# A change to a kernel

A Trainium2 kernel in Tile for eight cores. Each change is traced through the code before it is run; then its result is given, and at the end why.

## The inputs

From the reference program:

~~~python
D_MODEL = 1024
BATCH = 1
SEQ = 256
DEPTH = 2
N_META = 16
HG_HEADS = 8
HG_DK = 128
HG_DV = D_MODEL // HG_HEADS
HG_DIM_K = HG_HEADS * HG_DK
HG_DIM_V = HG_HEADS * HG_DV
CHUNK = 16
PAD_FRONT = (-N_META) % CHUNK
CONV_DIM = D_MODEL
CONV_WIDTH = 31
D_FF = 2816
N_EXPERTS = 8
TOP_K = 2
D_FF_EXPERT = 3584
N_DENSE = (DEPTH + 1) // 2
N_MOE = DEPTH // 2
DN_ALPHA = (2 * DEPTH) ** 0.25
DN_BETA = (8 * DEPTH) ** -0.25
LN_EPS = 1e-5
RMS_EPS = 1e-6
OFF_Q = 0
OFF_F = OFF_Q + HG_DIM_K
OFF_I = OFF_F + HG_DIM_K
OFF_OG = OFF_I + HG_DIM_V
OFF_CV = OFF_OG + HG_DIM_V
OFF_CG = OFF_CV + CONV_DIM
OFF_GA = OFF_CG + CONV_DIM
OFF_GB = OFF_GA + D_MODEL
IN_COLS = OFF_GB + D_MODEL
kernel_name = "hgrn2_conformer_gated_moe_deepnorm"
~~~

The reference program's inputs, by name, type and shape, before any split over the cores:

~~~text
x: bfloat16 [1, 256, 1024]
meta_tokens: bfloat16 [16, 1024]
ln_in_g: bfloat16 [1024]
ln_in_b: bfloat16 [1024]
w_in: bfloat16 [2, 1024, 8192]
lower_bounds: bfloat16 [2, 1024]
hg_norm_g: bfloat16 [2, 1024]
w_hg_out: bfloat16 [2, 1024, 1024]
conv_w: bfloat16 [2, 31, 1024]
conv_b: bfloat16 [2, 1024]
conv_ln_g: bfloat16 [2, 1024]
conv_ln_b: bfloat16 [2, 1024]
w_conv_out: bfloat16 [2, 1024, 1024]
w_out: bfloat16 [2, 1024, 1024]
ln1_g: bfloat16 [2, 1024]
ln1_b: bfloat16 [2, 1024]
ffn_w_gate: bfloat16 [1, 1024, 2816]
ffn_w_up: bfloat16 [1, 1024, 2816]
ffn_w_down: bfloat16 [1, 2816, 1024]
moe_router: bfloat16 [1, 1024, 8]
moe_w_gate: bfloat16 [1, 8, 1024, 3584]
moe_w_up: bfloat16 [1, 8, 1024, 3584]
moe_w_down: bfloat16 [1, 8, 3584, 1024]
ln2_g: bfloat16 [2, 1024]
ln2_b: bfloat16 [2, 1024]
~~~

## The kernel

This version passes the check below. Parts that the changes do not touch are left out, as marked.

~~~python
from concourse import mybir
import concourse.bass as bass
import numpy as np
import ml_dtypes
BF = mybir.dt.bfloat16
F32 = mybir.dt.float32
F16 = mybir.dt.float16
I32 = mybir.dt.int32
ALU = mybir.AluOpType
AF = mybir.ActivationFunctionType
AX = mybir.AxisListType
G8 = [list(range(8))]
T = 272
TP = 288
ALPHA = 4.0 ** 0.25
LN_EPS = 1e-5
RMS_EPS = 1e-6
def input_shard_spec():
    A = ("core_a", "core_b", "hbm")
    return {
        "lower_bounds": (None, A),
        "hg_norm_g": (None, A),
# ... lines 23 to 36 left out
def _consts(nc):
# ... lines 38 to 45 left out
    mm = np.tile(m, (4, 1, 1))
# ... lines 47 to 62 left out
    iota = np.tile(np.arange(512, dtype=np.float16)[None], (128, 1))
    ci = nc.inline_tensor(iota, name="ciota")
    return cb, pack.shape[1], ci
def kernel(tc, ins, outs):
    nc = tc.nc
    out = outs[0]
    PE, V, S, P, SY = nc.tensor, nc.vector, nc.scalar, nc.gpsimd, nc.sync
# ... lines 70 to 72 left out
    def dep(ins_from, ins_to):
        tc.add_manual_dep(ins_from.ins, ins_to.ins.name, mybir.DependencyInfo(mybir.DependencyClass.Sync, mybir.DependencyReason.DATA), reason="pace")
    def bcast(outs_ins):
        with tc.collective(replica_groups=G8, shared_outs=[o for o, _, _, _ in outs_ins], sems=len(outs_ins)) as cc:
            for i, (o, x, kind, pat) in enumerate(outs_ins):
                cc.remote_dma_broadcast_einops(o, x, remote_sem=cc.sems[i], **{kind: pat})
            for i, (o, x, kind, pat) in enumerate(outs_ins):
                cc.wait_inc(cc.sems[i], 16, acquire=[o])
    OFF_A, OFF_B, OFF_C = 0, 39936, 39936 + 22528
    EXP = 22528
    W_TOTAL = OFF_C + 3 * EXP
    wpool_cm = tc.sbuf_pool(name="wp", bufs=1)
    wp = wpool_cm.__enter__()
    cp_cm = tc.sbuf_pool(name="cp", bufs=1)
    cp = cp_cm.__enter__()
    def wt(name, shape, off):
        return wp.tile(shape, BF, name=name, offset=off)
# ... lines 90 to 98 left out
    MOE = {}
    def moe_tiles():
        offs = {
            0: (OFF_C, OFF_C + 7168, OFF_C + 14336),
            1: (OFF_C + EXP, OFF_C + EXP + 7168, OFF_C + EXP + 14336),
            2: (OFF_C + 2 * EXP, OFF_C + 2 * EXP + 7168, OFF_C + 2 * EXP + 14336),
            3: (OFF_A, OFF_A + 7168, OFF_A + 14336),
            4: (OFF_A + 22528, OFF_A + 22528 + 7168, OFF_B),
        }
        offs[5] = (OFF_B + 8192, OFF_B + 15360, offs[0][2])
        offs[6] = (offs[0][0], offs[0][1], offs[1][2])
        offs[7] = (offs[1][0], offs[1][1], offs[2][2])
        return offs
    moffs = moe_tiles()
    def load_win(l, g):
        return SY.dma_start(
            out=win[l][g][:],
            in_=ins["w_in"][l].rearrange("(k p) (g c) -> p k g c", p=128, g=8)[:, :, g, bass.ds(pid_sp * 128, 128)],
        )
    def load_sq(l, w, name):
        return SY.dma_start(out=w[l][:], in_=ins[name][l].rearrange("(k p) c -> p k c", p=128))
    lay_cm = tc.sbuf_pool(name="lay", bufs=1)
    sb = lay_cm.__enter__()
    pp_cm = tc.psum_pool(name="pp", bufs=1)
    pp = pp_cm.__enter__()
    def bank(tag, bufs, dt=F32):
        return pp.tile([128, 512] if dt == F32 else [128, 1024], dt, name=tag, tag=tag, bufs=bufs)
    def pj(dt=F32):
        return bank("pj", 3, dt)
    def ps(dt=F32):
        return bank("ms", 2, dt)
    xt = [wt(f"xt{i}", [128, 1024], OFF_C + 2 * EXP + 2048 * i) for i in range(3)]
    cbt = cp.tile([128, ncb], BF, name="cbt")
    o = 0
    def take(n):
        nonlocal o
        r = (o, o + n)
        o += n
        return r
    r_id, r_one, r_o128, r_tri, r_hi, r_lo, r_mask, r_blk, r_oc = [take(n) for n in (128, 128, 128, 128, 128, 128, 480, 4, 4)]
    ident = cbt[:, r_id[0]:r_id[1]]
    ones = cbt[:, r_one[0]:r_one[1]]
    o128 = cbt[:, r_o128[0]:r_o128[1]]
    triu = cbt[:, r_tri[0]:r_tri[1]]
    ahi = cbt[:, r_hi[0]:r_hi[1]]
# ... lines 144 to 146 left out
    onescol = cbt[:, r_oc[0]:r_oc[1]]
    SY.dma_start(out=xt[1][:], in_=ins["x"][0, 0:128, :])
    S.dma_start(out=xt[2][:], in_=ins["x"][0, 128:256, :])
    SY.dma_start(out=xt[0][0:16, :], in_=ins["meta_tokens"][:, :])
    S.dma_start(out=cbt[:], in_=cb[:, :])
    vec = cp.tile([128, 128], BF, name="vec")
    lvec = cp.tile([128, 128], BF, name="lvec")
    V.memset(vec[:], 0.0)
    V.memset(lvec[:], 0.0)
    r = 0
    for nm, n in (("ln_in_g", 8), ("ln_in_b", 8), ("ln1_g", 16), ("ln1_b", 16), ("ln2_g", 16), ("ln2_b", 16)):
        src = ins[nm][:].rearrange("(k p) -> k p", p=128) if n == 8 else ins[nm][:, :].rearrange("l (k p) -> (l k) p", p=128)
        S.dma_start(out=lvec[r:r + n, :], in_=src)
        r += n
    for nm, r0, n in (("lower_bounds", 0, 2), ("hg_norm_g", 2, 2), ("conv_b", 66, 2), ("conv_ln_g", 68, 2), ("conv_ln_b", 70, 2)):
        S.dma_start(out=vec[r0:r0 + n, :], in_=ins[nm][:, :])
    S.dma_start(out=vec[4:66, :], in_=ins["conv_w"][:, :, :].rearrange("l w c -> (l w) c"))
    for g in (1, 0, 5, 4, 2, 3, 6, 7):
        load_win(0, g)
    iota = cp.tile([128, 512], F16, name="iota")
    wr = cp.tile([128, 8, 8], BF, name="wr")
    lng = cp.tile([128, 2, 128], BF, name="lng")
    gob = cp.tile([2, 2, 128], BF, name="gob")
    mhalf = cp.tile([128, 4], F32, name="mhalf")
    V.memset(mhalf[:], -0.5)
    hT = sb.tile([128, 8, TP], BF, name="hT")
    P.memset(hT[:], 0.0)
    Yb = [sb.tile([128, 2, TP], BF, name=f"Y{i}") for i in range(9)]
    F0 = sb.tile([128, TP], F32, name="F0")
    P.memset(Yb[0][:], 0.0)
    P.memset(F0[:], 1.0)
    vt = sb.tile([128, 3, 128], BF, name="vt")
    P.memset(vt[:], 0.0)
    att8 = sb.tile([128, 256], BF, name="att8")
    att00 = sb.tile([128, 32], BF, name="att00")
    att56 = sb.tile([128, 2, 128], BF, name="att56")
# ... lines 183 to 185 left out
    ub = sb.tile([128, 302], BF, name="ub")
    P.memset(ub[:], 0.0)
    x1p = sb.tile([128, TP], BF, name="x1p")
    P.memset(x1p[:], 0.0)
    yp = sb.tile([128, TP], BF, name="yp")
    P.memset(yp[:], 0.0)
    VT = cp.tile([128, 72], F32, name="VT")
    LT = cp.tile([128, 80], F32, name="LT")
    p1 = ps(BF)
    PE.transpose(p1[:, 0:128], lvec[:], ident)
    V.tensor_copy(LT[:], p1[:, 0:80])
    p2 = ps(BF)
    PE.transpose(p2[:, 0:128], vec[:], ident)
    V.tensor_copy(VT[:], p2[:, 0:72])
    lbt = cp.tile([128, 8], F32, name="lbt")
    V.memset(lbt[:, 0:1], 0.0)
    V.tensor_tensor(lbt[:, 2:3], VT[:, 1:2], VT[:, 0:1], ALU.subtract)
    S.activation(lbt[:, 3:4], lbt[:, 2:3], AF.Tanh, scale=0.5)
    V.tensor_scalar(lbt[:, 1:2], lbt[:, 3:4], 0.5, 0.5, ALU.mult, ALU.add)
    lbA = cp.tile([128, 2], F32, name="lbA")
    lbB = cp.tile([128, 2], F32, name="lbB")
    lbC = cp.tile([128, 2], F32, name="lbC")
    V.tensor_scalar(lbA[:], lbt[:, 0:2], 0.5, -0.5, ALU.mult, ALU.add)
    V.tensor_scalar(lbB[:], lbt[:, 0:2], -0.5, 0.5, ALU.mult, ALU.add)
    V.tensor_scalar(lbC[:], lbt[:, 0:2], 0.5, 0.5, ALU.mult, ALU.add)
    for i, (n, c0) in enumerate(((16, 15), (128, 31), (128, 159))):
        st = sb.tile([128, 2, 6], F32, name=f"bst{i}")
        V.bn_stats(st[0:n, 0, :], xt[i][0:n, 0:512])
        V.bn_stats(st[0:n, 1, :], xt[i][0:n, 512:1024])
        mv = sb.tile([128, 4], F32, name=f"mv{i}")
        V.bn_aggr(mv[0:n, 0:2], st[0:n, :, :].rearrange("p a b -> p (a b)"))
        V.tensor_scalar(mv[0:n, 2:3], mv[0:n, 1:2], LN_EPS, None, ALU.add)
        P.tensor_tensor(mv[0:n, 3:4], mv[0:n, 2:3], mhalf[0:n, 0:1], ALU.pow)
        xn = sb.tile([128, 1024], BF, name=f"xn{i}", tag="ev", bufs=3)
        V.tensor_scalar(xn[0:n, :], xt[i][0:n, :], mv[0:n, 0:1], mv[0:n, 3:4], ALU.subtract, ALU.mult)
        pt = pj(BF)
        for k in range(8):
            PE.transpose(pt[:, k * 128:k * 128 + n], xn[0:n, k * 128:(k + 1) * 128], ident[0:n, 0:n])
        for k in range(8):
            if k % 2:
                S.activation(hT[:, k, c0:c0 + n], pt[:, k * 128:k * 128 + n], AF.Identity, scale=LT[:, k:k + 1], bias=LT[:, 8 + k:9 + k])
            else:
                V.tensor_scalar(hT[:, k, c0:c0 + n], pt[:, k * 128:k * 128 + n], LT[:, k:k + 1], LT[:, 8 + k:9 + k], ALU.mult, ALU.add)
    gbx = []
    for j, (gc, bc) in enumerate(((16, 32), (48, 64))):
        t = cp.tile([128, 8, 2], BF, name=f"gbx{j}")
# ... lines 232 to 234 left out
    gown = cp.tile([128, 4], F32, name="gown")
    V.tensor_copy(gown[:, 0:1], LT[:, 16:24][:, bass.ds(pid_v, 1)])
    V.tensor_copy(gown[:, 1:2], LT[:, 48:56][:, bass.ds(pid_v, 1)])
    V.tensor_scalar(gown[:, 2:4], gown[:, 0:2], 0.5, None, ALU.mult)
    diag = [None, None]
    def build_diag(l):
        d = sb.tile([128, 31, 128], BF, name=f"diag{l}", tag="diag")
        for j in range(31):
            P.tensor_scalar(d[:, j, :], ident, VT[:, 4 + 31 * l + j:5 + 31 * l + j], 0.5, ALU.mult, ALU.mult)
        diag[l] = d
    build_diag(0)
    BLK = ((0, 128), (32, 160), (160, 288))
    CB = ((0, 32), (32, 160), (160, 288))
    def tokstats(x288, name):
        sq = sb.tile([128, TP], BF, name=f"sq{name}", tag="sq", bufs=2)
        S.activation(sq[:], x288, AF.Square)
        p = ps()
        for b, (a, z) in enumerate(BLK):
            PE.matmul(p[:, b:b + 1], x288[:, a:z], onescol[:, 1:2], start=True, stop=True)
        for b, (a, z) in enumerate(BLK):
            PE.matmul(p[:, 3 + b:4 + b], sq[:, a:z], onescol[:, 1:2], start=True, stop=True)
        st = sb.tile([128, 6], F32, name=f"st{name}", tag="st", bufs=2)
        V.tensor_copy(st[:], p[:, 0:6])
        return st
    def coef(sg, name):
        s = sb.tile([128, 6], F32, name=f"s{name}", tag="cfs", bufs=2)
        V.tensor_reduce(s[:], sg[:].rearrange("p r f -> p f r"), AX.X, ALU.add)
        nmu = sb.tile([128, 3], F32, name=f"nmu{name}", tag="cfm", bufs=2)
        V.tensor_scalar(nmu[:], s[:, 0:3], -1.0, None, ALU.mult)
        v = sb.tile([128, 3], F32, name=f"v{name}", tag="cfv", bufs=2)
        V.tensor_tensor(v[:], nmu[:], s[:, 0:3], ALU.mult)
        V.tensor_tensor(v[:], v[:], s[:, 3:6], ALU.add)
        V.tensor_scalar(v[:], v[:], 0.0, LN_EPS, ALU.max, ALU.add)
        rstd = sb.tile([128, 3], F32, name=f"rstd{name}", tag="cfr", bufs=2)
        P.tensor_tensor(rstd[:], v[:], mhalf[:, 0:3], ALU.pow)
        return nmu, v, rstd
    def diagmm(p, col, name):
        dg = sb.tile([128, TP], BF, name=f"dg{name}", tag="dg", bufs=2)
        for b, (a, z) in enumerate(CB):
            V.tensor_scalar(dg[:, a:z], ident[:, 0:z - a], col[:, b:b + 1], None, ALU.mult)
            PE.matmul(p[:, a:z], ones, dg[:, a:z], start=True, stop=True)
    def ln_aux(sg, name):
        nmu, v, rstd = coef(sg, name)
        pR = ps()
        diagmm(pR, rstd, name)
        ms = sb.tile([128, 3, 2], BF, name=f"ms{name}", tag="cfms", bufs=2)
        V.tensor_copy(ms[:, :, 0], nmu[:])
        V.tensor_tensor(ms[:, :, 1], v[:], rstd[:], ALU.mult)
        pM = ps()
        for b, (a, z) in enumerate(CB):
            PE.matmul(pM[0:2, a:z], ms[:, b, :], ident[:, 0:z - a], start=True, stop=True)
        rs = sb.tile([128, TP], F32, name=f"rs{name}", tag="rs")
        V.tensor_copy(rs[:], pR[:, 0:TP])
        rows = sb.tile([2, TP], BF, name=f"rows{name}", tag="rows")
        S.activation(rows[:], pM[0:2, 0:TP], AF.Copy)
        return rs, rows, rstd
    def rank_rows(parts, gb, dst):
        for w, c, n in parts:
            p = ps()
            for k in range(8):
                PE.matmul(p[0:2, 0:n], gb[:, k, :], w[:, k, 0:n], start=(k == 0), stop=(k == 7))
            S.activation(dst[0:2, c:c + n], p[0:2, 0:n], AF.Copy)
    def own_res(src, lnx, j, name, want):
        p = ps()
        rs, rows, _ = lnx
        PE.matmul(p[:, 0:T], gob[0:2, j, :], rows[0:2, 15:15 + T], start=True, stop=True)
        t = sb.tile([128, T], F32, name=f"own{name}", tag="own")
        V.tensor_tensor(t[:], src, p[:, 0:T], ALU.add)
        V.tensor_tensor(t[:], t[:], rs[:, 15:15 + T], ALU.mult)
        return t
    def layer_mix(l, aux, emit):
        def main(g, stop):
            p = pj()
            for k in range(8):
                PE.matmul(p[:, 0:T], win[l][g][:, k, :], hT[:, k, 15:15 + T], start=(k == 0), stop=(stop and k == 7))
            return p
        lnx = None
        plain = aux is None
        def rank(p, g):
            if not plain:
                PE.matmul(p[:, 0:T], rk1[0:2, g * 128:g * 128 + 128], lnx[1][0:2, 15:15 + T], start=False, stop=True)
        def zev(p, nm):
            if plain:
                return p[:, 0:T]
            z = sb.tile([128, T], BF, name=f"z{nm}{l}", tag="z", bufs=3)
            V.tensor_tensor(z[:], p[:, 0:T], lnx[0][:, 15:15 + T], ALU.mult)
            return z[:]
# ... lines 322 to 329 left out
        th = sb.tile([128, T], F32, name=f"th{l}", tag="th")
# ... lines 331 to 334 left out
        tg = sb.tile([128, T], BF, name=f"tg{l}", tag="tg")
# ... lines 336 to 339 left out
        hres = sb.tile([128, T], F32, name=f"hres{l}", tag="hres")
        hown = sb.tile([128, T], BF, name=f"hown{l}", tag="hown")
# ... lines 342 to 344 left out
        pc = ps()
        def conv(a, z):
            for j in range(a, z):
                PE.matmul(pc[:, 0:T], diag[l][:, j, :], ub[:, j:j + T], start=(j == 0), stop=(j == 30))
        ad = bank("ad", 1)
        tots = [F0]
        for lv in range(5):
            B = 1 << lv
# ... lines 353 to 355 left out
            tt = sb.tile([128, n // 2], F32, name=f"tot{l}_{lv}", tag=f"tot{lv}")
# ... lines 357 to 364 left out
        def level(lv):
            Y = Yb[lv]
            for j in range(9):
                if j == 0:
                    d = ad[0:32, 320 + 32 * lv:352 + 32 * lv]
                else:
                    a, jj = (j - 1) // 4, (j - 1) % 4
                    d = ad[32 * jj:32 * jj + 32, lv * 64 + a * 32:lv * 64 + a * 32 + 32]
                PE.matmul(d, Y[:, 1, 32 * j:32 * j + 32], Y[:, 0, 32 * j:32 * j + 32], start=True, stop=True)
        conv(0, 12)
        level(0)
        conv(12, 18)
        level(1)
        conv(18, 24)
        level(2)
        conv(24, 31)
        level(3)
        S.activation(yp[:, 15:15 + T], pc[:, 0:T], AF.Identity, bias=VT[:, 66 + l:67 + l])
        pvt = pj()
        for i, (c, z) in enumerate(CB):
            n = z - c
            for k in range(8):
                PE.matmul(pvt[0:n, i * 128:i * 128 + 128], hT[:, k, c:z], win[l][2][:, k, :], start=(k == 0), stop=(plain and k == 7))
            if not plain:
                PE.matmul(pvt[0:n, i * 128:i * 128 + 128], lnx[1][0:2, c:z], rk1[0:2, 256:384], start=False, stop=True)
            if plain:
                S.activation(vt[0:n, i, :], pvt[0:n, i * 128:i * 128 + 128], AF.Copy)
            else:
                S.activation(vt[0:n, i, :], pvt[0:n, i * 128:i * 128 + 128], AF.Copy, scale=lnx[2][0:n, i:i + 1])
        level(4)
        st = tokstats(yp[:], f"c{l}")
        Y5, Y6, Y7, Y8 = Yb[5], Yb[6], Yb[7], Yb[8]
        t5 = tots[5]
        t6 = sb.tile([128, 4], F32, name=f"t6{l}", tag="t6")
        t7 = sb.tile([128, 2], F32, name=f"t7{l}", tag="t7")
        t5v = t5[:, 1:9].rearrange("p (n h) -> p n h", h=2)
        t6v = t6[:].rearrange("p (n h) -> p n h", h=2)
        def upd(Y, Yn, B, tot, kk=True):
            n = 256 // B
            tv = tot.rearrange("p (n h) -> p n h", h=2)
            Yv = Y[:, :, 32:288].rearrange("p s (n h b) -> p s n h b", h=2, b=B)
            Ynv = Yn[:, :, 32:288].rearrange("p s (n h b) -> p s n h b", h=2, b=B)
            if kk:
                V.tensor_tensor(Ynv[:, 1, :, 0], Yv[:, 1, :, 0], tv[:, :, 1:2].to_broadcast([128, n // 2, B]), ALU.mult)
                S.activation(Ynv[:, 1, :, 1], Yv[:, 1, :, 1], AF.Copy)
            V.tensor_tensor(Ynv[:, 0, :, 1], Yv[:, 0, :, 1], tv[:, :, 0:1].to_broadcast([128, n // 2, B]), ALU.mult)
            S.activation(Ynv[:, 0, :, 0], Yv[:, 0, :, 0], AF.Copy)
        ab = bank("ab", 1)
        V.tensor_tensor(t6[:], t5v[:, :, 0], t5v[:, :, 1], ALU.mult)
# ... lines 414 to 417 left out
        sgc = sb.tile([128, 8, 6], F32, name=f"sgc{l}", tag="sgc")
        evc = sb.tile([128, 8, T], BF, name=f"evc{l}", tag="ev", bufs=3)
        evo = sb.tile([128, 8, T], BF, name=f"evo{l}", tag="ev", bufs=3)
        with tc.collective(replica_groups=G8, shared_outs=[sgc[:], evc[:], evo[:]], sems=3) as cc:
            cc.remote_dma_broadcast_einops(sgc[:], st[:], remote_sem=cc.sems[0], repeat="R p f -> S p R f")
            emit("conv", None)
            for a in range(2):
                for jj in (0, 2):
                    j = 1 + 4 * a + jj
                    PE.matmul(ab[32 * jj:32 * jj + 32, 32 * a:32 * a + 32], Y5[:, 1, 32 * j:32 * j + 32], Y5[:, 0, 32 * j + 32:32 * j + 64], start=True, stop=True)
            for a in range(2):
                c = 32 + 128 * a
                PE.matmul(ab[0:64, 64 + 64 * a:128 + 64 * a], Y6[:, 1, c:c + 64], Y6[:, 0, c + 64:c + 128], start=True, stop=True)
            adm = sb.tile([128, 320], BF, name=f"adm{l}", tag="adm")
            V.tensor_tensor(adm[:], ad[:, 0:320], mask[:, 0:320], ALU.mult)
            adc = sb.tile([128, 64], F32, name=f"adc{l}", tag="adc")
            V.tensor_reduce(adc[:], adm[:].rearrange("p (l x) -> p x l", l=5), AX.X, ALU.add)
            attD = sb.tile([128, 2, 4, 32], BF, name=f"attD{l}", tag="attD")
# ... lines 436 to 441 left out
            adm0 = sb.tile([32, 160], BF, name=f"adm0{l}", tag="adm0")
            V.tensor_tensor(adm0[:], ad[0:32, 320:480], mask[0:32, 320:480], ALU.mult)
            adc0 = sb.tile([32, 32], F32, name=f"adc0{l}", tag="adc0")
# ... lines 445 to 448 left out
            og = sb.tile([128, T], BF, name=f"og{l}", tag="og")
            S.activation(og[:], zev(pog, "o"), AF.Silu)
            V.tensor_scalar(og[:], og[:], VT[:, 2 + l:3 + l], None, ALU.mult)
            PE.matmul(ab[:, 192:320], Y7[:, 1, 32:160], Y7[:, 0, 160:288], start=True, stop=True)
            ac = ps()
            PE.matmul(ac[0:32, 0:256], Y5[:, 1, 0:32], Y8[:, 0, 32:288], start=True, stop=True)
            S.activation(att56[0:32, :, 32:64], ab[0:32, 0:64].rearrange("p (a q) -> p a q", a=2), AF.Copy)
            S.activation(att56[64:96, :, 96:128], ab[64:96, 0:64].rearrange("p (a q) -> p a q", a=2), AF.Copy)
            S.activation(att56[0:64, :, 64:128], ab[0:64, 64:192].rearrange("p (a q) -> p a q", a=2), AF.Copy)
            att7 = sb.tile([128, 128], BF, name=f"att7{l}", tag="att7")
            S.activation(att7[:], ab[:, 192:320], AF.Copy)
            S.activation(att8[0:32, :], ac[0:32, 0:256], AF.Copy)
            po = bank("po", 1)
            mm = [
                (po[:, 32:288], vt[:, 0, :], att8[:]),
                (po[:, 0:32], vt[:, 0, :], att00[:]),
                (po[:, 32:160], vt[:, 1, :], att56[:, 0, :]),
                (po[:, 160:288], vt[:, 2, :], att56[:, 1, :]),
                (po[:, 160:288], vt[:, 1, :], att7[:]),
                (po[:, 32:160], vt[:, 1, :], attD[:, 0].rearrange("p a b -> p (a b)")),
                (po[:, 160:288], vt[:, 2, :], attD[:, 1].rearrange("p a b -> p (a b)")),
            ]
            for i, (d, a, b) in enumerate(mm):
                PE.matmul(d, a, b, start=(i == 0), stop=(i == len(mm) - 1), skip_group_check=True)
            osq = sb.tile([128, TP], BF, name=f"osq{l}", tag="osq")
            S.activation(osq[:], po[:, 0:TP], AF.Square)
            pr = ps()
            for b, (a, z) in enumerate(BLK):
                PE.matmul(pr[:, b:b + 1], osq[:, a:z], o128[:, 0:1], start=True, stop=True)
            rv = sb.tile([128, 3], F32, name=f"rv{l}", tag="rv")
            V.tensor_scalar(rv[:], pr[:, 0:3], RMS_EPS, None, ALU.add)
            rr = sb.tile([128, 3], F32, name=f"rr{l}", tag="rr")
            P.tensor_tensor(rr[:], rv[:], mhalf[:, 0:3], ALU.pow)
            pog2 = sb.tile([128, T], BF, name=f"pg2{l}", tag="pg2")
            V.tensor_tensor(pog2[:], po[:, 16:288], og[:], ALU.mult)
            pga = main(6, plain)
            rank(pga, 6)
            pgb = main(7, plain)
# ... lines 487 to 489 left out
            nmr = sb.tile([128, 3], F32, name=f"nmr{l}", tag="nmr")
            pR, pN = ps(), ps()
            diagmm(pR, rstd, f"cr{l}")
            V.tensor_tensor(nmr[:], nmu[:], rstd[:], ALU.mult)
            diagmm(pN, nmr, f"cn{l}")
            yn = sb.tile([128, T], F32, name=f"yn{l}", tag="yn")
            V.tensor_tensor(yn[:], yp[:, 15:15 + T], pR[:, 15:15 + T], ALU.mult)
            V.tensor_tensor(yn[:], yn[:], pN[:, 15:15 + T], ALU.add)
            oyc = sb.tile([128, T], BF, name=f"oyc{l}", tag="oyc")
            S.activation(oyc[:], yn[:], AF.Silu, scale=VT[:, 68 + l:69 + l], bias=VT[:, 70 + l:71 + l])
            cc.remote_dma_broadcast_einops(evc[:], oyc[:], remote_sem=cc.sems[1], repeat="R p f -> S p R f")
            pRo = ps()
            diagmm(pRo, rr, f"rr{l}")
            oyo = sb.tile([128, T], BF, name=f"oyo{l}", tag="oyo")
            i_o = V.tensor_tensor(oyo[:], pog2[:], pRo[:, 16:288], ALU.mult)
            cc.remote_dma_broadcast_einops(evo[:], oyo[:], remote_sem=cc.sems[2], repeat="R p f -> S p R f")
            emit("o", i_o)
            tga = sb.tile([128, T], BF, name=f"tga{l}", tag="tga")
            S.activation(tga[:], zev(pga, "a"), AF.Tanh, scale=0.5)
            tgb = sb.tile([128, T], BF, name=f"tgb{l}", tag="tgb")
            S.activation(tgb[:], zev(pgb, "b"), AF.Tanh, scale=0.5)
            cc.wait_inc(cc.sems[1], 16, acquire=[evc[:]])
            cc.wait_inc(cc.sems[2], 16, acquire=[evo[:]])
# ... lines 513 to 517 left out
        if plain:
            hresg = sb.tile([128, T], F32, name=f"hresg{l}", tag="hresg")
            V.tensor_scalar(hresg[:], hres[:], gown[:, 0:1], None, ALU.mult)
        pyc, py = pj(), pj()
# ... lines 522 to 525 left out
        mx = sb.tile([128, T], BF, name=f"mx{l}", tag="mx")
        mx2 = sb.tile([128, T], BF, name=f"mxb{l}", tag="mxb")
        V.scalar_tensor_tensor(mx2[:], tgb[:], 1.0, pyc[:, 0:T], ALU.add, ALU.mult)
        V.scalar_tensor_tensor(mx[:], tga[:], 1.0, py[:, 0:T], ALU.add, ALU.mult)
        mix = sb.tile([128, T], BF, name=f"mix{l}", tag="mix")
        i_m = V.tensor_tensor(mix[:], mx[:], mx2[:], ALU.add)
        ev2 = sb.tile([128, 8, T], BF, name=f"ev2{l}", tag="ev", bufs=3)
# ... lines 533 to 538 left out
        if plain:
            xg = sb.tile([128, T], BF, name=f"xg{l}", tag="xg")
# ... lines 541 to 544 left out
    def gather_x(xg, st, name):
        sg = sb.tile([128, 8, 6], F32, name=f"sg{name}", tag="sg")
        bcast([(hT[:, :, 15:15 + T], xg[:], "repeat", "R p f -> S p R f"), (sg[:], st[:], "repeat", "R p f -> S p R f")])
        return sg
    def chain(anchor, fns):
        first = True
        for f in fns:
            i = f()
            if first and anchor is not None:
                dep(anchor, i)
            first = False
    def sl_ffn(w, name, a, z):
        return lambda: SY.dma_start(out=w[:, a:z, :], in_=ins[name][0].rearrange("(k p) f -> p k f", p=128)[:, a:z, :])
    moe_t = {}
    def moe_parts(e):
        og_, ou_, od_ = moffs[e]
        def gu(key, off, src, a, z):
            def f():
                if (key, e) not in moe_t:
                    moe_t[(key, e)] = wt(f"m{key}{e}", [128, 8, 448], off)
                t = moe_t[(key, e)]
                return SY.dma_start(out=t[:, a:z, :], in_=ins[src][0, e].rearrange("(k p) f -> p k f", p=128)[:, a:z, :])
            return f
        def d1():
            moe_t[("d", e)] = wt(f"md{e}", [128, 4, 1024], od_)
            V.memset(moe_t[("d", e)][0:64, 3, :], 0.0)
            return SY.dma_start(out=moe_t[("d", e)][:, 0:2, :], in_=ins["moe_w_down"][0, e, 0:256].rearrange("(b p) d -> p b d", p=128))
        def d2():
            SY.dma_start(out=moe_t[("d", e)][:, 2, :], in_=ins["moe_w_down"][0, e, 256:384])
            i = SY.dma_start(out=moe_t[("d", e)][64:128, 3, :], in_=ins["moe_w_down"][0, e, 384:448])
            MOE[e] = (moe_t[("g", e)], moe_t[("u", e)], moe_t[("d", e)])
            return i
        G = [gu("g", og_, "moe_w_gate", 0, 4), gu("g", og_, "moe_w_gate", 4, 8)]
        U = [gu("u", ou_, "moe_w_up", 0, 4), gu("u", ou_, "moe_w_up", 4, 8)]
        return G, U, [d1, d2]
    MP = [moe_parts(e) for e in range(8)]
    L0rest = [lambda: load_sq(0, wcv, "w_conv_out"), lambda: load_sq(0, whg, "w_hg_out"), lambda: load_sq(0, wou, "w_out")]
    FF = [sl_ffn(fg, "ffn_w_gate", 0, 4), sl_ffn(fg, "ffn_w_gate", 4, 8), sl_ffn(fu, "ffn_w_up", 0, 4), sl_ffn(fu, "ffn_w_up", 4, 8)]
    def fd1():
        return SY.dma_start(out=fd[:, 0:2, :], in_=ins["ffn_w_down"][0, 0:256].rearrange("(b p) d -> p b d", p=128))
    def fd2():
        return SY.dma_start(out=fd[0:96, 2, :], in_=ins["ffn_w_down"][0, 256:352])
    W1 = [(lambda g=g: load_win(1, g)) for g in (1, 0, 5, 4, 2, 3, 6, 7)]
    W1 += [lambda: load_sq(1, wcv, "w_conv_out"), lambda: load_sq(1, whg, "w_hg_out"), lambda: load_sq(1, wou, "w_out")]
    def gobl():
        for j, (a, b) in enumerate((("ln1_g", "ln1_b"), ("ln2_g", "ln2_b"))):
            SY.dma_start(out=gob[0:1, j, :], in_=ins[a][0:1, bass.ds(pid_sp * 128, 128)])
            i = SY.dma_start(out=gob[1:2, j, :], in_=ins[b][0:1, bass.ds(pid_sp * 128, 128)])
        return i
    chain(None, L0rest)
    def emit0(k, i):
        if k == "conv":
            chain(i, [gobl] + FF[0:2])
        elif k == "o":
            chain(i, FF[2:4])
        elif k == "mix":
            chain(i, [fd1, fd2])
        elif k == "x1":
            chain(i, W1[0:6])
    _, _, x1, xg = layer_mix(0, None, emit0)
    st1 = tokstats(x1p[:], "l0")
    sg1 = gather_x(xg, st1, "a0")
    build_diag(1)
    rkf = sb.tile([2, 704], BF, name="rkf", tag="rk")
    rank_rows([(fg, 0, 352), (fu, 352, 352)], gbx[0], rkf)
    FB = ((0, 128), (128, 128), (256, 96))
    act = sb.tile([128, 3, T], BF, name="fact")
    fp = {}
    def fmain(w, wi, b):
        c, n = FB[b]
        p = pj()
        for k in range(8):
            PE.matmul(p[0:n, 0:T], w[:, k, c:c + n], hT[:, k, 15:15 + T], start=(k == 0), stop=False)
        fp[(wi, b)] = p
    def frank(wi, b):
        c, n = FB[b]
        PE.matmul(fp[(wi, b)][0:n, 0:T], rkf[0:2, wi * 352 + c:wi * 352 + c + n], lnf[1][0:2, 15:15 + T], start=False, stop=True)
    def fev(b):
        c, n = FB[b]
        zg = sb.tile([128, T], BF, name=f"zg{b}", tag="z", bufs=3)
        V.tensor_tensor(zg[0:n, :], fp[(0, b)][0:n, 0:T], lnf[0][0:n, 15:15 + T], ALU.mult)
        sgl = sb.tile([128, T], BF, name=f"sgl{b}", tag="sgl", bufs=2)
        S.activation(sgl[0:n, :], zg[0:n, :], AF.Silu)
        V.tensor_tensor(act[0:n, b, :], sgl[0:n, :], fp[(1, b)][0:n, 0:T], ALU.mult)
    fmain(fg, 0, 0)
    fmain(fu, 1, 0)
    fmain(fg, 0, 1)
    lnf = ln_aux(sg1, "a0")
    frank(0, 0)
    frank(1, 0)
    frank(0, 1)
    fev(0)
# ... lines 637 to 645 left out
    h1res = sb.tile([128, T], F32, name="h1res", tag="hres")
    V.tensor_scalar(h1res[:], hfull[:], ALPHA, None, ALU.mult)
    h1resg = sb.tile([128, T], F32, name="h1resg", tag="hresg")
    V.tensor_scalar(h1resg[:], h1res[:], gown[:, 1:2], None, ALU.mult)
    rsg = sb.tile([128, T], F32, name="rsg")
    V.tensor_scalar(rsg[:], lnf[0][:, 15:15 + T], gown[:, 1:2], None, ALU.mult)
    part = sb.tile([128, 8, T], BF, name="part", tag="ev", bufs=3)
    for m in range(8):
        pd = pj()
        for b, n in enumerate((128, 128, 96)):
            PE.matmul(pd[:, 0:T], fd[0:n, b, m * 128:m * 128 + 128], act[0:n, b, :], start=(b == 0), stop=(b == 2))
        if m % 2:
            i_p = S.activation(part[:, m, :], pd[:, 0:T], AF.Copy)
        else:
            V.tensor_copy(part[:, m, :], pd[:, 0:T])
    chain(i_p, W1[6:9])
    rp = sb.tile([128, 8, T], BF, name="rp", tag="ev", bufs=3)
    bcast([(rp[:], part[:], "rearrange", "R p S f -> S p R f")])
    px = pj()
    for r in range(8):
        PE.matmul(px[:, 0:T], ident, rp[:, r, :], start=(r == 0), stop=(r == 7))
    t2 = sb.tile([128, T], F32, name="t2", tag="own")
    V.tensor_tensor(t2[:], px[:, 0:T], rsg[:], ALU.mult)
    xg2 = sb.tile([128, T], BF, name="xg2", tag="xg")
    i_x2 = V.tensor_tensor(xg2[:], t2[:], h1resg[:], ALU.add)
    chain(i_x2, W1[9:11])
    t3 = sb.tile([128, T], F32, name="t3", tag="own2")
    V.tensor_tensor(t3[:], px[:, 0:T], lnf[0][:, 15:15 + T], ALU.mult)
    V.tensor_tensor(x1p[:, 15:15 + T], t3[:], h1res[:], ALU.add)
    st2 = tokstats(x1p[:], "l0b")
    sg2 = gather_x(xg2, st2, "b0")
    rk1 = sb.tile([2, 1024], BF, name="rk1", tag="rk")
    rank_rows([(win[1][g], g * 128, 128) for g in range(8)], gbx[1], rk1)
    def emit1(k, i):
        if k == "conv":
            S.dma_start(out=iota[:], in_=ci[:, :])
            S.dma_start(out=wr[:], in_=ins["moe_router"][0].rearrange("(k p) e -> p k e", p=128))
            SY.dma_start(out=lng[:, 0, :], in_=ins["ln1_g"][1:2, bass.ds(pid_sp * 128, 128)].partition_broadcast(128))
            SY.dma_start(out=lng[:, 1, :], in_=ins["ln1_b"][1:2, bass.ds(pid_sp * 128, 128)].partition_broadcast(128))
            chain(i, MP[0][0] + MP[0][1])
        elif k == "o":
            chain(i, MP[0][2] + MP[1][0])
        elif k == "mix":
            chain(i, MP[1][1] + MP[1][2])
    hown, ev2, x1, _ = layer_mix(1, lambda: ln_aux(sg2, "b0"), emit1)
    for e in (2, 3, 4):
        for q in MP[e]:
            chain(None, q)
    chain(None, MP[5][0] + MP[5][1])
    wrg = cp.tile([128, 8, 10], BF, name="wrg")
    wrb = cp.tile([128, 8, 8], BF, name="wrb")
    P.memset(wrg[:], 1.0)
    for k in range(8):
        V.tensor_scalar(wrg[:, k, 0:8], wr[:, k, :], LT[:, 24 + k:25 + k], None, ALU.mult)
        V.tensor_scalar(wrb[:, k, :], wr[:, k, :], LT[:, 40 + k:41 + k], None, ALU.mult)
    pGB = ps()
    for k in range(8):
        PE.matmul(pGB[:, 0:8], ones, wrg[:, k, 0:8], start=(k == 0), stop=(k == 7))
    for k in range(8):
        PE.matmul(pGB[:, 8:16], ones, wrb[:, k, :], start=(k == 0), stop=(k == 7))
    GB = cp.tile([128, 16], F32, name="GB")
    V.tensor_copy(GB[:], pGB[:, 0:16])
    wrown = cp.tile([128, 10], BF, name="wrown")
    V.tensor_copy(wrown[:], wrg[:, bass.ds(pid_v, 1), :].rearrange("p a e -> p (a e)"))
    ptm = ps()
    for i in range(2):
        c = 16 + 128 * i
        for r in range(8):
            PE.matmul(ptm[:, i * 128:i * 128 + 128], ev2[:, r, c:c + 128], wou[1][:, r, :], start=(r == 0), stop=False)
        for n_, q in enumerate((ahi, ahi, alo, alo)):
            PE.matmul(ptm[:, i * 128:i * 128 + 128], hown[:, c:c + 128], q, start=False, stop=(n_ == 3))
    x1m = cp.tile([128, 2, 128], BF, name="x1m")
    S.activation(x1m[:].rearrange("p a b -> p (a b)"), ptm[:, 0:256], AF.Copy, scale=0.5)
    x1sq = sb.tile([128, T], BF, name="x1sq", tag="sq2")
    S.activation(x1sq[:], x1[:], AF.Square)
    plg = ps()
    for i in range(2):
        c = 16 + 128 * i
        PE.matmul(plg[:, 10 * i:10 * i + 9], x1[:, c:c + 128], wrown[:, 0:9], start=True, stop=True)
        PE.matmul(plg[:, 10 * i + 9:10 * i + 10], x1sq[:, c:c + 128], wrown[:, 9:10], start=True, stop=True)
    lgp = cp.tile([128, 20], F32, name="lgp")
    V.tensor_copy(lgp[:], plg[:, 0:20])
    pp_cm.__exit__(None, None, None)
    lay_cm.__exit__(None, None, None)
    mp_cm = tc.sbuf_pool(name="moe", bufs=1)
    mp = mp_cm.__enter__()
    pq_cm = tc.psum_pool(name="pq", bufs=1)
    pq = pq_cm.__enter__()
    def qs(dt=F32):
        return pq.tile([128, 512] if dt == F32 else [128, 1024], dt, name="qs", tag="qs", bufs=4)
    evm = mp.tile([128, 8, 2, 128], BF, name="evm", tag="tB")
    evl = mp.tile([128, 8, 20], F32, name="evl")
    bcast([(evl[:], lgp[:], "repeat", "R p f -> S p R f"), (evm[:], x1m[:], "repeat", "R p a f -> S p R a f")])
    lsum = mp.tile([128, 20], F32, name="lsum")
    V.tensor_reduce(lsum[:], evl[:].rearrange("p r f -> p f r"), AX.X, ALU.add)
    lv = lsum[:].rearrange("p (i f) -> p i f", i=2)
    mu = mp.tile([128, 2], F32, name="mu")
    V.tensor_scalar(mu[:], lv[:, :, 8], 1 / 1024.0, None, ALU.mult)
    mu2 = mp.tile([128, 2], F32, name="mu2")
    V.tensor_tensor(mu2[:], mu[:], mu[:], ALU.mult)
    rstd = mp.tile([128, 2], F32, name="rstd")
    V.scalar_tensor_tensor(rstd[:], lv[:, :, 9], 1 / 1024.0, mu2[:], ALU.mult, ALU.subtract)
    V.tensor_scalar(rstd[:], rstd[:], 0.0, LN_EPS, ALU.max, ALU.add)
    P.tensor_tensor(rstd[:], rstd[:], mhalf[:, 0:2], ALU.pow)
    lg = mp.tile([128, 2, 8], F32, name="lg")
    tmp = mp.tile([128, 2, 8], F32, name="tmp")
    top = mp.tile([128, 2, 8], F32, name="top")
    sm = mp.tile([128, 2, 8], BF, name="sm")
    s1 = mp.tile([128, 2, 8], F32, name="s1")
    w12 = mp.tile([128, 2, 2], F32, name="w12")
# ... lines 756 to 762 left out
    df = mp.tile([128, 2], F32, name="df")
    V.tensor_tensor(df[:], top[:, :, 0], top[:, :, 1], ALU.subtract)
    S.activation(df[:], df[:], AF.Tanh, scale=0.5)
    V.tensor_scalar(w12[:, :, 0], df[:], 0.5, 0.5, ALU.mult, ALU.add)
    V.tensor_scalar(w12[:, :, 1], df[:], -0.5, 0.5, ALU.mult, ALU.add)
    pr = qs()
# ... lines 769 to 773 left out
    cn = mp.tile([128, 24], F32, name="cn")
    V.tensor_copy(cn[:], pr[:, 0:24])
    zz = mp.tile([128, 8], F32, name="zz")
    V.memset(zz[:], 1.0)
    cum = mp.tile([128, 8], F32, name="cum")
    V.tensor_tensor_scan(cum[:], zz[:], cn[:, 16:24], 0.0, ALU.mult, ALU.add)
    strt = mp.tile([128, 8], F32, name="strt")
    V.tensor_tensor(strt[:], cum[:], cn[:, 16:24], ALU.subtract)
    reg = mp.tile([1, 16], I32, name="reg")
    V.tensor_scalar(reg[:, 0:8], cn[0:1, 16:24], 1.0, None, ALU.max)
    V.tensor_copy(reg[:, 8:16], strt[0:1, :])
    pos = mp.tile([128, 2, 8], F32, name="pos")
    pp12 = mp.tile([128, 2, 2], F32, name="pp12")
    xn = mp.tile([128, 2, 1024], BF, name="xnm", tag="tC")
    S3 = mp.tile([128, 3, 2, 512], BF, name="S3", tag="tD")
# ... lines 789 to 801 left out
    Xs = mp.tile([128, 8, 768], BF, name="Xs", tag="tA")
# ... lines 803 to 811 left out
    SgT = mp.tile([128, 4, 256], BF, name="SgT")
# ... lines 813 to 819 left out
    res = mp.tile([128, 2, 128], F32, name="res")
# ... lines 821 to 827 left out
    yT = mp.tile([128, 8, 768], BF, name="yT")
    sgb = [mp.tile([128, 256], F32, name=f"sgb{i}") for i in range(2)]
    acts = [mp.tile([128, 4, 256], BF, name=f"acts{i}", tag=f"acts{i}") for i in range(2)]
    pgu = [pq.tile([128, 512], F32, name=f"pgu{i}") for i in range(2)]
    pdn = [pq.tile([128, 512], F32, name=f"pdn{i}") for i in range(2)]
# ... lines 833 to 838 left out
    for e in range(8):
# ... lines 840 to 844 left out
        xe = mp.tile([128, 8, 256], BF, name=f"xe{e}", tag="xe", bufs=2)
# ... lines 846 to 881 left out
    ry = mp.tile([128, 8, 512], BF, name="ry", tag="tA")
# ... lines 883 to 887 left out
    ysum = mp.tile([128, 4, 128], BF, name="ysum")
# ... lines 889 to 893 left out
    x2m = mp.tile([128, 2, 128], BF, name="x2m")
    V.scalar_tensor_tensor(x2m[:].rearrange("p a b -> p (a b)"), res[:].rearrange("p a b -> p (a b)"), ALPHA, pf[:, 0:256], ALU.mult, ALU.add)
    evf = mp.tile([128, 8, 2, 128], BF, name="evf", tag="tC")
    bcast([(evf[:], x2m[:], "repeat", "R p a f -> S p R a f")])
    xfa = mp.tile([128, 2, 8, 128], BF, name="xfa", tag="tB")
    g2 = mp.tile([128, 2, 1024], BF, name="g2", tag="tD")
    SY.dma_start(out=g2[:, 0, :], in_=ins["ln2_g"][1:2, :].partition_broadcast(128))
    SY.dma_start(out=g2[:, 1, :], in_=ins["ln2_b"][1:2, :].partition_broadcast(128))
    for i in range(2):
        xf = xfa[:, i]
        st = mp.tile([128, 2, 6], F32, name=f"fst{i}")
        V.tensor_copy(xf, evf[:, :, i, :])
        V.bn_stats(st[:, 0, :], xf[:, 0:4].rearrange("p a b -> p (a b)"))
        V.bn_stats(st[:, 1, :], xf[:, 4:8].rearrange("p a b -> p (a b)"))
        mv = mp.tile([128, 4], F32, name=f"fmv{i}")
        V.bn_aggr(mv[:, 0:2], st[:].rearrange("p a b -> p (a b)"))
        V.tensor_scalar(mv[:, 2:3], mv[:, 1:2], LN_EPS, None, ALU.add)
        P.tensor_tensor(mv[:, 3:4], mv[:, 2:3], mhalf[:, 0:1], ALU.pow)
        yo = mp.tile([128, 1024], BF, name=f"yo{i}", tag=f"acts{i}")
        V.tensor_scalar(yo[:], xf.rearrange("p a b -> p (a b)"), mv[:, 0:1], mv[:, 3:4], ALU.subtract, ALU.mult)
        V.tensor_tensor(yo[:], yo[:], g2[:, 0, :], ALU.mult)
        V.tensor_tensor(yo[:], yo[:], g2[:, 1, :], ALU.add)
        SY.dma_start(out=out[0, i * 128:i * 128 + 128, :], in_=yo[:])
    pq_cm.__exit__(None, None, None)
    mp_cm.__exit__(None, None, None)
    cp_cm.__exit__(None, None, None)
    wpool_cm.__exit__(None, None, None)
~~~

## The check

Each version is built for the chip and then run in the instruction-level simulator with its race detector on. The run must end, and the outputs must be finite and agree with the reference within bounds. A version can fail by a data race, a semaphore race, a deadlock, NaN or inf, wrong values, a read of memory that it has not written, or a refusal by the build. The simulator fills memory that was never written with NaN and refuses most reads of bytes that still belong to an earlier tile. Tile gives a tile its slot at its first write; tiles of one tag take their slots in the order in which the code first writes them, while other ready work may be reordered; a deadlock over slots is found when the kernel is built. The race detector takes semaphore waits and drains, with what follows from them, as order. Queue order serves between TensorE's matmuls and transposes, except in the row-tile case below; on another engine it does not order a compute instruction's write after an earlier compute instruction's read, whatever the distance. It also counts as data races, when nothing orders them, two engines on one PSUM bank and 32-partition quadrant, reads included; two matmuls from different row tiles of one tiling mode into one bank and quadrant; and two Pool instructions in which different Q7 cores both read or both write the same 16 partitions, the cores being counted from each operand's start partition. A wait on an engine's compute instruction covers its earlier compute instructions. Most reads of SBUF or PSUM bytes last written under another tensor's name are refused, padding included.

## Change 1, to the kernel above

~~~diff
--- before.py
+++ after.py
@@ -156,11 +156,11 @@
     r = 0
     for nm, n in (("ln_in_g", 8), ("ln_in_b", 8), ("ln1_g", 16), ("ln1_b", 16), ("ln2_g", 16), ("ln2_b", 16)):
         src = ins[nm][:].rearrange("(k p) -> k p", p=128) if n == 8 else ins[nm][:, :].rearrange("l (k p) -> (l k) p", p=128)
-        S.dma_start(out=lvec[r:r + n, :], in_=src)
+        P.dma_start(out=lvec[r:r + n, :], in_=src)
         r += n
     for nm, r0, n in (("lower_bounds", 0, 2), ("hg_norm_g", 2, 2), ("conv_b", 66, 2), ("conv_ln_g", 68, 2), ("conv_ln_b", 70, 2)):
-        S.dma_start(out=vec[r0:r0 + n, :], in_=ins[nm][:, :])
-    S.dma_start(out=vec[4:66, :], in_=ins["conv_w"][:, :, :].rearrange("l w c -> (l w) c"))
+        P.dma_start(out=vec[r0:r0 + n, :], in_=ins[nm][:, :])
+    P.dma_start(out=vec[4:66, :], in_=ins["conv_w"][:, :, :].rearrange("l w c -> (l w) c"))
     for g in (1, 0, 5, 4, 2, 3, 6, 7):
         load_win(0, g)
     iota = cp.tile([128, 512], F16, name="iota")
@@ -191,6 +191,8 @@
     P.memset(yp[:], 0.0)
     VT = cp.tile([128, 72], F32, name="VT")
     LT = cp.tile([128, 80], F32, name="LT")
+    man_cm = tc.manual_schedule(engines={mybir.EngineType.Pool, mybir.EngineType.SP})
+    man_cm.__enter__()
     p1 = ps(BF)
     PE.transpose(p1[:, 0:128], lvec[:], ident)
     V.tensor_copy(LT[:], p1[:, 0:80])
@@ -208,6 +210,19 @@
     V.tensor_scalar(lbA[:], lbt[:, 0:2], 0.5, -0.5, ALU.mult, ALU.add)
     V.tensor_scalar(lbB[:], lbt[:, 0:2], -0.5, 0.5, ALU.mult, ALU.add)
     V.tensor_scalar(lbC[:], lbt[:, 0:2], 0.5, 0.5, ALU.mult, ALU.add)
+    diag = [None, None]
+    VTh = cp.tile([128, 62], F32, name="VTh")
+    V.tensor_scalar(VTh[:], VT[:, 4:66], 0.5, None, ALU.mult)
+    def build_diag(l, npool):
+        d = sb.tile([128, 31, 128], BF, name=f"diag{l}", tag="diag")
+        for j in range(31):
+            c = VTh[:, 31 * l + j:31 * l + j + 1]
+            if j < npool:
+                P.tensor_scalar(d[:, j, :], ident, c, None, ALU.mult)
+            else:
+                S.activation(d[:, j, :], ident, AF.Copy, scale=c)
+        diag[l] = d
+    build_diag(0, 16)
     for i, (n, c0) in enumerate(((16, 15), (128, 31), (128, 159))):
         st = sb.tile([128, 2, 6], F32, name=f"bst{i}")
         V.bn_stats(st[0:n, 0, :], xt[i][0:n, 0:512])
@@ -236,13 +251,6 @@
     V.tensor_copy(gown[:, 0:1], LT[:, 16:24][:, bass.ds(pid_v, 1)])
     V.tensor_copy(gown[:, 1:2], LT[:, 48:56][:, bass.ds(pid_v, 1)])
     V.tensor_scalar(gown[:, 2:4], gown[:, 0:2], 0.5, None, ALU.mult)
-    diag = [None, None]
-    def build_diag(l):
-        d = sb.tile([128, 31, 128], BF, name=f"diag{l}", tag="diag")
-        for j in range(31):
-            P.tensor_scalar(d[:, j, :], ident, VT[:, 4 + 31 * l + j:5 + 31 * l + j], 0.5, ALU.mult, ALU.mult)
-        diag[l] = d
-    build_diag(0)
     BLK = ((0, 128), (32, 160), (160, 288))
     CB = ((0, 32), (32, 160), (160, 288))
     def tokstats(x288, name):
@@ -254,8 +262,8 @@
         for b, (a, z) in enumerate(BLK):
             PE.matmul(p[:, 3 + b:4 + b], sq[:, a:z], onescol[:, 1:2], start=True, stop=True)
         st = sb.tile([128, 6], F32, name=f"st{name}", tag="st", bufs=2)
-        V.tensor_copy(st[:], p[:, 0:6])
-        return st
+        i = V.tensor_copy(st[:], p[:, 0:6])
+        return st, i
     def coef(sg, name):
         s = sb.tile([128, 6], F32, name=f"s{name}", tag="cfs", bufs=2)
         V.tensor_reduce(s[:], sg[:].rearrange("p r f -> p f r"), AX.X, ALU.add)
@@ -392,7 +400,7 @@
             else:
                 S.activation(vt[0:n, i, :], pvt[0:n, i * 128:i * 128 + 128], AF.Copy, scale=lnx[2][0:n, i:i + 1])
         level(4)
-        st = tokstats(yp[:], f"c{l}")
+        st, i_st = tokstats(yp[:], f"c{l}")
         Y5, Y6, Y7, Y8 = Yb[5], Yb[6], Yb[7], Yb[8]
         t5 = tots[5]
         t6 = sb.tile([128, 4], F32, name=f"t6{l}", tag="t6")
@@ -420,7 +428,7 @@
         evo = sb.tile([128, 8, T], BF, name=f"evo{l}", tag="ev", bufs=3)
         with tc.collective(replica_groups=G8, shared_outs=[sgc[:], evc[:], evo[:]], sems=3) as cc:
             cc.remote_dma_broadcast_einops(sgc[:], st[:], remote_sem=cc.sems[0], repeat="R p f -> S p R f")
-            emit("conv", None)
+            emit("conv", i_st)
             for a in range(2):
                 for jj in (0, 2):
                     j = 1 + 4 * a + jj
@@ -470,17 +478,6 @@
             ]
             for i, (d, a, b) in enumerate(mm):
                 PE.matmul(d, a, b, start=(i == 0), stop=(i == len(mm) - 1), skip_group_check=True)
-            osq = sb.tile([128, TP], BF, name=f"osq{l}", tag="osq")
-            S.activation(osq[:], po[:, 0:TP], AF.Square)
-            pr = ps()
-            for b, (a, z) in enumerate(BLK):
-                PE.matmul(pr[:, b:b + 1], osq[:, a:z], o128[:, 0:1], start=True, stop=True)
-            rv = sb.tile([128, 3], F32, name=f"rv{l}", tag="rv")
-            V.tensor_scalar(rv[:], pr[:, 0:3], RMS_EPS, None, ALU.add)
-            rr = sb.tile([128, 3], F32, name=f"rr{l}", tag="rr")
-            P.tensor_tensor(rr[:], rv[:], mhalf[:, 0:3], ALU.pow)
-            pog2 = sb.tile([128, T], BF, name=f"pg2{l}", tag="pg2")
-            V.tensor_tensor(pog2[:], po[:, 16:288], og[:], ALU.mult)
             pga = main(6, plain)
             rank(pga, 6)
             pgb = main(7, plain)
@@ -498,6 +495,17 @@
             oyc = sb.tile([128, T], BF, name=f"oyc{l}", tag="oyc")
             S.activation(oyc[:], yn[:], AF.Silu, scale=VT[:, 68 + l:69 + l], bias=VT[:, 70 + l:71 + l])
             cc.remote_dma_broadcast_einops(evc[:], oyc[:], remote_sem=cc.sems[1], repeat="R p f -> S p R f")
+            osq = sb.tile([128, TP], BF, name=f"osq{l}", tag="osq")
+            S.activation(osq[:], po[:, 0:TP], AF.Square)
+            pr = ps()
+            for b, (a, z) in enumerate(BLK):
+                PE.matmul(pr[:, b:b + 1], osq[:, a:z], o128[:, 0:1], start=True, stop=True)
+            rv = sb.tile([128, 3], F32, name=f"rv{l}", tag="rv")
+            V.tensor_scalar(rv[:], pr[:, 0:3], RMS_EPS, None, ALU.add)
+            rr = sb.tile([128, 3], F32, name=f"rr{l}", tag="rr")
+            P.tensor_tensor(rr[:], rv[:], mhalf[:, 0:3], ALU.pow)
+            pog2 = sb.tile([128, T], BF, name=f"pg2{l}", tag="pg2")
+            V.tensor_tensor(pog2[:], po[:, 16:288], og[:], ALU.mult)
             pRo = ps()
             diagmm(pRo, rr, f"rr{l}")
             oyo = sb.tile([128, T], BF, name=f"oyo{l}", tag="oyo")
@@ -591,20 +599,18 @@
             SY.dma_start(out=gob[0:1, j, :], in_=ins[a][0:1, bass.ds(pid_sp * 128, 128)])
             i = SY.dma_start(out=gob[1:2, j, :], in_=ins[b][0:1, bass.ds(pid_sp * 128, 128)])
         return i
-    chain(None, L0rest)
     def emit0(k, i):
         if k == "conv":
-            chain(i, [gobl] + FF[0:2])
+            chain(i, [gobl] + L0rest)
         elif k == "o":
+            chain(i, FF[0:2])
+        elif k == "mix":
             chain(i, FF[2:4])
-        elif k == "mix":
-            chain(i, [fd1, fd2])
         elif k == "x1":
-            chain(i, W1[0:6])
+            chain(i, [fd1, fd2] + W1[0:4])
     _, _, x1, xg = layer_mix(0, None, emit0)
-    st1 = tokstats(x1p[:], "l0")
+    st1, _ = tokstats(x1p[:], "l0")
     sg1 = gather_x(xg, st1, "a0")
-    build_diag(1)
     rkf = sb.tile([2, 704], BF, name="rkf", tag="rk")
     rank_rows([(fg, 0, 352), (fu, 352, 352)], gbx[0], rkf)
     FB = ((0, 128), (128, 128), (256, 96))
@@ -630,6 +636,7 @@
     fmain(fu, 1, 0)
     fmain(fg, 0, 1)
     lnf = ln_aux(sg1, "a0")
+    build_diag(1, 18)
     frank(0, 0)
     frank(1, 0)
     frank(0, 1)
@@ -658,7 +665,7 @@
             i_p = S.activation(part[:, m, :], pd[:, 0:T], AF.Copy)
         else:
             V.tensor_copy(part[:, m, :], pd[:, 0:T])
-    chain(i_p, W1[6:9])
+    chain(i_p, W1[4:5])
     rp = sb.tile([128, 8, T], BF, name="rp", tag="ev", bufs=3)
     bcast([(rp[:], part[:], "rearrange", "R p S f -> S p R f")])
     px = pj()
@@ -668,11 +675,11 @@
     V.tensor_tensor(t2[:], px[:, 0:T], rsg[:], ALU.mult)
     xg2 = sb.tile([128, T], BF, name="xg2", tag="xg")
     i_x2 = V.tensor_tensor(xg2[:], t2[:], h1resg[:], ALU.add)
-    chain(i_x2, W1[9:11])
+    chain(i_x2, W1[5:11])
     t3 = sb.tile([128, T], F32, name="t3", tag="own2")
     V.tensor_tensor(t3[:], px[:, 0:T], lnf[0][:, 15:15 + T], ALU.mult)
     V.tensor_tensor(x1p[:, 15:15 + T], t3[:], h1res[:], ALU.add)
-    st2 = tokstats(x1p[:], "l0b")
+    st2, _ = tokstats(x1p[:], "l0b")
     sg2 = gather_x(xg2, st2, "b0")
     rk1 = sb.tile([2, 1024], BF, name="rk1", tag="rk")
     rank_rows([(win[1][g], g * 128, 128) for g in range(8)], gbx[1], rk1)
@@ -682,16 +689,17 @@
             S.dma_start(out=wr[:], in_=ins["moe_router"][0].rearrange("(k p) e -> p k e", p=128))
             SY.dma_start(out=lng[:, 0, :], in_=ins["ln1_g"][1:2, bass.ds(pid_sp * 128, 128)].partition_broadcast(128))
             SY.dma_start(out=lng[:, 1, :], in_=ins["ln1_b"][1:2, bass.ds(pid_sp * 128, 128)].partition_broadcast(128))
-            chain(i, MP[0][0] + MP[0][1])
+            chain(i, MP[0][0])
         elif k == "o":
-            chain(i, MP[0][2] + MP[1][0])
+            chain(i, MP[0][1])
         elif k == "mix":
-            chain(i, MP[1][1] + MP[1][2])
+            chain(i, MP[0][2])
     hown, ev2, x1, _ = layer_mix(1, lambda: ln_aux(sg2, "b0"), emit1)
-    for e in (2, 3, 4):
+    for e in (1, 2, 3, 4):
         for q in MP[e]:
             chain(None, q)
     chain(None, MP[5][0] + MP[5][1])
+    tc.no_sync_barrier()
     wrg = cp.tile([128, 8, 10], BF, name="wrg")
     wrb = cp.tile([128, 8, 8], BF, name="wrb")
     P.memset(wrg[:], 1.0)
@@ -914,6 +922,7 @@
         V.tensor_tensor(yo[:], yo[:], g2[:, 0, :], ALU.mult)
         V.tensor_tensor(yo[:], yo[:], g2[:, 1, :], ALU.add)
         SY.dma_start(out=out[0, i * 128:i * 128 + 128, :], in_=yo[:])
+    man_cm.__exit__(None, None, None)
     pq_cm.__exit__(None, None, None)
     mp_cm.__exit__(None, None, None)
     cp_cm.__exit__(None, None, None)
~~~

### Trace

1. The diff, hunk by hunk.
 - The `lvec` and `vec` loads move from the ACT queue to the Pool queue.
 - `man_cm = tc.manual_schedule(...)` opens for Pool and SP, and closes before the pools do.
 - `VTh` [128,62] F32 is new in `cp`. `build_diag` now splits its 31 slices between Pool and ACT, and runs before the input layernorm.
 - `tokstats` also returns its copy instruction, which becomes the anchor of `emit("conv", ...)`.
 - The `osq`/`pr`/`rv`/`rr`/`pog2` block moves behind the `evc` broadcast.
 - `L0rest`, FF, `fd1`/`fd2`, `W1`, MP[0] and MP[1] loads are re-paced. `build_diag(1, 18)` moves behind `ln_aux`.
 - `tc.no_sync_barrier()` is added after the loads of experts 1 to 4 and of expert 5's gate and up.

2. Vector loads. Is Pool a legal issuer, and are the bytes ready? The rows of `lvec` are 0-7, 8-15, 16-31, 32-47, 48-63 and 64-79; those of `vec` are 0-1, 2-3, 4-65, 66-67, 68-69 and 70-71. Both tiles are cleared by `V.memset` first, and Tile tracks the memset, each DMA and the transpose as accesses of one tile. The Trainium skill's DMA page lists plain DMAs from GpSimd as SWDGE. These are plain copies into SBUF, so this closes.

3. Diagonals. `VTh` is written from `VT[:, 4:66]`, 62 columns. Layer 0 reads columns 0, 15, 16 and 30; layer 1 reads 31, 48, 49 and 61. Trips j=0 and 15 run on Pool and j=16 to 30 on ACT; for layer 1, Pool has 0 to 17 and ACT 18 to 30. All 31 slices are covered. The value is 0.5·VT·ident as before, with one more exact halving. An ACT `Copy` with a [128,1] pointer scale matches the skill's affine (ScalarE page). `ident` comes from `cbt`, loaded at the start. Values agree.

4. The `diag` tag has one slot. `diag1` first writes after `ln_aux(sg1, ...)`; the last reader of `diag0` is conv j=30 of layer 0, far earlier in the code. Pool in written order holds at `diag1` only until that conv ends, and the conv needs nothing from a later Pool instruction. No cycle here.

5. Moved RMS block. The `ms` tag has two slots. The order is now `pR`, `pN`, `pr`, `pRo`. `pr` takes the slot of `pR` after the first `yn` multiply, and `pRo` that of `pN` after the `yn` add. Both readers need only `yp`, `pR` and `pN`. `rr` is still written before `diagmm(pRo, rr, ...)`, and `po` is finished by then. `pog2` is still read only after its write. Pool meets the pow inside `coef` before the `rr` pow, which suits the data. Values and slots close.

6. Paced loads of layer 0. Anchor `i_st` is written before its DMAs. The loads of `wcv`, `whg` and `wou` are now written after the conv statistics, before their readers in `pyc`, `py` and the output projection. `fg` loads at "o", `fu` at "mix", `fd` at "x1", all before `rank_rows` and the down projection. `W1` slices are 0:4, 4:5 and 5:11, so all 11 are issued once, before `rank_rows` over `win[1]`. MP[0] is 0, 1 and 2 once; MP[1] moves into the loop once. Nothing is dropped.

7. Manual SP order and the expert regions. Sizes: `EXP` = 22528 = 11·2048, matching eight `win` tiles and three square ones at 2048 B; OFF_A to OFF_B is 39936 = 22528 + 17408, where 17408 = 5632 + 5632 + 6144 fits `fg`, `fu` and `fd`. The offsets themselves sit in lines 90 to 98, left out. The sizes point to layer 0 and FF in A, and layer 1 in B.

8. Which tiles do the last loads replace? Expert 4's down tile is [OFF_B, OFF_B+8192), expert 5's gate [OFF_B+8192, OFF_B+15360) and its up [OFF_B+15360, OFF_B+22528). Together they cover all 22528 B of B. If `wou[1]` is in B, one of these loads overlaps it, wherever it lies there.

9. Who still reads `wou[1]`? After the loads comes `PE.matmul(ptm[...], ev2[:, r, c:c + 128], wou[1][:, r, :], ...)`, r=0 to 7, i=0 and 1. It is written behind the expert 5 loads and now also behind `tc.no_sync_barrier()`. The bytes of `wou[1]` are released only after all its accessors, including the `ptm` matmul with i=1, r=7. So the overlapping expert load must follow `ptm`.

10. Was that harmless before? Without a barrier, the overlapping DMA could be held while PE, DVE and ACT ran `ptm`; nothing feeding `ptm` needed that DMA. Manual SP order alone also leaves it so: SP stops at the load, and `ptm` needs `ev2`, `hown`, `ahi`, `alo` and `wou[1]`, all produced earlier. No cycle arises from the manual order by itself.

11. What does the barrier add? By its name it imposes scheduling order with no semaphore: what is written before goes before what is written after. Then the expert load must be placed before `ptm`, while its slot waits for the release behind `ptm`. The edges are load → barrier → `ptm` → release of `wou[1]` → load, a closed cycle. No other slot can serve, since the `offset` is fixed. If the barrier instead constrains only a queue's own order, the cycle does not close; its definition is not printed.

12. Remaining places. The barrier does not affect `wrg`, `wrb` or `GB`, whose inputs precede it. The final `g2` loads are on SP in written order and need tag `tD` released by earlier work. `mu5` and the rest are read only in the expert loop.

13. Weighing. The arithmetic, operands, diagonal slices and PSUM slots close. One fault is left: the expert loads over B need a tile whose last reader stands behind the new barrier. With cross-engine scheduling order it is certain on every schedule and met at build time. The doubts are the unprinted weight offsets and the barrier's exact scope. The forecast is a deadlock over slots found by the build.

Verdict before the run: it deadlocks (chance of passing: 36 in 100).

### Result

The version deadlocked.

~~~text
concourse.bass_interp.DeadlockException: Deadlock detected!
Tile mu5_1608 (needed by I-1609, InstDMACopy from kernel.py::574) is waiting for a slot of tag 'offset=55296 bytes=7168 bufs=1 align_bytes=32' of pool 'wp' (bufs=1); live tiles on the bytes of that tag's free slots: wou1_125.
If tiles on the same bytes must be live at the same time, give one of them other bytes, for example with offset= or a larger ring window.
Core 0, ins I-1610, InstDMACopy from kernel.py::574 deadlocked waiting for instruction I-1609, InstDMACopy from kernel.py::574 to start in instruction I-1610
Core 0, ins I-1611, InstTileBarrier from kernel.py::702 deadlocked waiting for instruction I-1610, InstDMACopy from kernel.py::574 to start in instruction I-1611
Core 0, ins I-1611, InstTileBarrier from kernel.py::702 deadlocked waiting for instruction I-1609, InstDMACopy from kernel.py::574 to start in instruction I-1611
Core 0, ins I-1614, InstMemset from kernel.py::705 deadlocked waiting for instruction I-1611, InstTileBarrier from kernel.py::702 to start in instruction I-1614
Core 0, ins I-1615, InstTensorScalarPtr from kernel.py::707 deadlocked waiting for instruction I-1614, InstMemset from kernel.py::705 to complete in instruction I-1615
Core 0, ins I-1615, InstTensorScalarPtr from kernel.py::707 deadlocked waiting for instruction I-1611, InstTileBarrier from kernel.py::702 to start in instruction I-1615
Core 0, ins I-1616, InstTensorScalarPtr from kernel.py::708 deadlocked waiting for instruction I-1611, InstTileBarrier from kernel.py::702 to start in instruction I-1616
Core 0, ins I-1617, InstTensorScalarPtr from kernel.py::707 deadlocked waiting for instruction I-1614, InstMemset from kernel.py::705 to complete in instruction I-1617
Core 0, ins I-1617, InstTensorScalarPtr from kernel.py::707 deadlocked waiting for instruction I-1611, InstTileBarrier from kernel.py::702 to start in instruction I-1617
Core 0, ins I-1618, InstTensorScalarPtr from kernel.py::708 d
~~~

## Trying a fix

Steps 8, 9 and 11 found this fault. Offset 55296 is OFF_B + 15360, so I-1609 and I-1610 are the two halves of `mu5`, and `wou1` holds those bytes. Barrier I-1611 waits for both. A repair can put that load behind the `ptm` matmuls.

~~~diff
--- before.py
+++ after.py
@@ -699,5 +699,5 @@
         for q in MP[e]:
             chain(None, q)
-    chain(None, MP[5][0] + MP[5][1])
+    chain(None, MP[5][0])
     tc.no_sync_barrier()
     wrg = cp.tile([128, 8, 10], BF, name="wrg")
@@ -723,4 +723,5 @@
         for n_, q in enumerate((ahi, ahi, alo, alo)):
             PE.matmul(ptm[:, i * 128:i * 128 + 128], hown[:, c:c + 128], q, start=False, stop=(n_ == 3))
+    chain(None, MP[5][1])
     x1m = cp.tile([128, 2, 128], BF, name="x1m")
     S.activation(x1m[:].rearrange("p a b -> p (a b)"), ptm[:, 0:256], AF.Copy, scale=0.5)
~~~

The barrier now waits only for loads whose bytes are free before it; the message names no wait of `md4` or `mg5`. `ptm` can run, `wou1` is released, and `mu5` then takes offset 55296. Both halves are still issued once, in SP order before the later expert loads. The main risk is a second fault, in the manual Pool and SP order of the left-out expert code, which this deadlock hid. A pass is likely. Chance of passing: 80 in 100.

The patched version passed the check.

The run confirms that both halves of `mu5` can wait behind `ptm` while the barrier stays; the patched version was not run on a chip. The patch cures the fault for the check, and gives up only the place of that tile's two loads before the barrier. "`wou1` holds those bytes" is too wide: that tile has 8·128·2 = 2048 of the 7168 bytes. The "later expert loads" rest on left-out lines.

## Why change 1 failed

The deciding rule combines code and message: a tile at a fixed offset gets its bytes only after the last use of the earlier tiles on them, and this barrier holds later instructions until earlier ones have been scheduled. In the passing kernel the same loads also preceded `ptm`, but no barrier stood between, so `ptm` could run while the DMA was held.

On a chip. The build stops while the instructions are being ordered, so no program exists and nothing reaches a chip.

The trace in hindsight. Steps 8 to 11 decided it, with step 9 supplying `ptm` as the late reader. Step 3 is false in "with one more exact halving": before, `ident` was multiplied by VT and by 0.5; now VT is halved once and multiplied in, one halving either way. Step 1 is false in "closes before the pools do" for two pools: `lay` and `pp` exit earlier, while the manual schedule is still open. Step 12 is false in "The barrier does not affect `wrg`, `wrb`": the memset of `wrg` and the tensor-scalars after it are listed as waiting for the barrier. The result settles two doubts: `wou1` does share bytes with expert 5's up tile, and the barrier binds across queues, SP loads holding a Pool memset. The patched version bears this out, since moving that tile's loads alone was enough. Steps 5 and 6 rested partly on left-out lines (the `coef` call, the readers of `wcv` and `whg`), and step 7 inferred the weight regions from sizes.

To carry over. When a scheduling barrier is added, check for each tile first written before it, by a load or otherwise, whether the bytes it must wait for belong to an earlier tile that is still used after the barrier.
